# A change to a kernel

A Trainium2 kernel in Tile for eight cores. Each change is traced through the code before it is run; then its result is given, and at the end why.

## The inputs

From the reference program:

~~~python
D_MODEL = 1024
BATCH = 1
SEQ = 512
DEPTH = 2
HEAD_DIM = 64
N_HEADS_A = D_MODEL // (2 * HEAD_DIM)
N_HEADS_B = D_MODEL // (2 * HEAD_DIM)
N_KV_B = N_HEADS_B // 4
N_HEADS_C = D_MODEL // HEAD_DIM
WINDOW_B = 128
DILATION_PAIRS = ((128, 1), (512, 4), (2048, 16))
BLOCK = 128
D_FF = 4 * D_MODEL
EPS = 1e-6
EVEN_IN_WIDTH = 3 * N_HEADS_A * HEAD_DIM + N_HEADS_B * HEAD_DIM + 2 * N_KV_B * HEAD_DIM
EVEN_MIX_WIDTH = (N_HEADS_A + N_HEADS_B) * HEAD_DIM
ODD_IN_WIDTH = 3 * N_HEADS_C * HEAD_DIM + N_HEADS_C
ODD_MIX_WIDTH = N_HEADS_C * HEAD_DIM
kernel_name = "hybrid_dilated_swa_sink_fox_sqrelu"
_drawn_inputs = setup_float32
def setup_float32(seed: int = 0) -> dict:
    key = jax.random.key(0)
    ks = jax.random.split(key, 18)
    n_even = (DEPTH + 1) // 2
    n_odd = DEPTH // 2
    d = D_MODEL
    def nrm(k, shape, fan_in):
        return jax.random.normal(k, shape, jnp.float32) * fan_in ** -0.5
    def gain(k, shape):
        return 1.0 + 0.02 * jax.random.normal(k, shape, jnp.float32)
    return {
        "x": jax.random.normal(ks[0], (BATCH, SEQ, d), jnp.float32),
        "g_mix": gain(ks[1], (DEPTH, d)),
        "g_mlp": gain(ks[2], (DEPTH, d)),
        "w_in_even": nrm(ks[3], (n_even, d, EVEN_IN_WIDTH), d),
        "a_q_gain": gain(ks[4], (n_even, HEAD_DIM)),
        "a_k_gain": gain(ks[5], (n_even, HEAD_DIM)),
        "b_q_gain": gain(ks[6], (n_even, HEAD_DIM)),
        "b_k_gain": gain(ks[7], (n_even, HEAD_DIM)),
        "b_sinks": 0.5 * jax.random.normal(ks[8], (n_even, N_HEADS_B), jnp.float32),
        "w_out_even": nrm(ks[9], (n_even, EVEN_MIX_WIDTH, d), EVEN_MIX_WIDTH),
        "w_in_odd": nrm(ks[10], (n_odd, d, ODD_IN_WIDTH), d),
        "b_forget": jax.random.uniform(ks[11], (n_odd, N_HEADS_C), jnp.float32, 2.0, 6.0),
        "c_q_gain": gain(ks[12], (n_odd, HEAD_DIM)),
        "c_k_gain": gain(ks[13], (n_odd, HEAD_DIM)),
        "w_out_odd": nrm(ks[14], (n_odd, ODD_MIX_WIDTH, d), ODD_MIX_WIDTH),
        "w_up": nrm(ks[15], (DEPTH, d, D_FF), d),
        "w_down": nrm(ks[16], (DEPTH, D_FF, d), D_FF),
    }
def setup_float32(seed=0):
    import zlib
    import numpy as np
    out = dict(_drawn_inputs(seed))
    spreads = {}
    factors = {'g_mix': 4.632,
     'a_q_gain': 8.0,
     'a_k_gain': 8.0,
     'b_q_gain': 8.0,
     'b_k_gain': 8.0,
     'c_q_gain': 8.0,
     'c_k_gain': 8.0,
     'b_sinks': 64.0}
    for name, (base, spread) in spreads.items():
        noise = np.random.default_rng([zlib.crc32(name.encode()), seed]).standard_normal(out[name].shape)
        drawn = base * np.exp(spread * noise) if base else spread * noise
        out[name] = __import__('jax').numpy.asarray(drawn.astype(out[name].dtype))
    for name, factor in factors.items():
        out[name] = (out[name] * factor).astype(out[name].dtype)
    return out
def setup_inputs():
    return {k: jnp.asarray(v).astype(jnp.bfloat16) for k, v in setup_float32(0).items()}
~~~

## The kernel

This version passes the check below.

~~~python
import math
import numpy as np
import ml_dtypes
from concourse import bass, mybir
ALL = ("core_a", "core_b", "hbm")
F32 = mybir.dt.float32
BF = mybir.dt.bfloat16
FP = mybir.dt.float16
FR = mybir.dt.float32r
ALU = mybir.AluOpType
AF = mybir.ActivationFunctionType
EPS = 1e-6
NEG = -1.0e30
BIG = 3.0e38
def input_shard_spec():
    return {
        "g_mlp": (None, ALL),
        "w_out_even": (None, None, ALL),
        "w_out_odd": (None, None, ALL),
        "w_up": (None, None, ALL),
        "w_down": (None, ALL, None),
    }
def _tables():
    p = np.arange(128)[:, None]
    ta = np.full((8, 128, 512), NEG, np.float32)
    tb = np.full((8, 128, 256), NEG, np.float32)
    da = 384 + p - np.arange(512)[None, :]
    db = 128 + p - np.arange(256)[None, :]
    mult = np.zeros(da.shape)
    mult += (da >= 0) & (da <= 128)
    mult += (da >= 0) & (da % 4 == 0) & (da <= 512)
    mult += (da >= 0) & (da % 16 == 0) & (da <= 2048)
    ok = mult > 0
    okb = (db >= 0) & (db < 128)
    slopes = 2.0 ** (-8.0 * np.arange(1, 17) / 16)
    for c in range(8):
        ta[c][ok] = (np.log(np.maximum(mult, 1)) - slopes[8 + c] * da)[ok]
        tb[c][okb] = (-slopes[c] * db)[okb]
    return ta, tb
def _consts():
    c = np.zeros((128, 896), np.float32)
    c[:, 0:128] = np.eye(128)
    c[0:64, 128:192] = 1.0
    c[64:128, 192:256] = 1.0
    q, k = np.arange(128)[:, None], np.arange(128)[None, :]
    c[:, 256:384] = np.where(k > q, NEG, 0.0)
    c[:, 384:512] = np.where(q <= k, 1.0, 0.0)
    c[:, 512:896] = 1.0
    return c.astype(ml_dtypes.bfloat16)
def kernel(tc, ins, outs):
    nc = tc.nc
    out = outs[0]
    ta_np, tb_np = _tables()
    ta_d = nc.inline_tensor(ta_np, name="tab_a")
    tb_d = nc.inline_tensor(tb_np, name="tab_b")
    cst_d = nc.inline_tensor(_consts(), name="cst")
    G = [list(range(8))]
    with tc.sbuf_pool(name="sb", bufs=1) as sb, tc.psum_pool(name="ps", bufs=1) as ps:
        def T(shape, dt, name):
            return sb.tile(shape, dt, name=name)
        def W(shape, dt, tag, bufs):
            return sb.tile(shape, dt, name=tag, tag=tag, bufs=bufs)
        def mm():
            return ps.tile([128, 512], F32, name="mm", tag="mm", bufs=3)
        def sc():
            return ps.tile([128, 512], F32, name="sc", tag="sc", bufs=3)
        def tp(dt=BF):
            return ps.tile([128, 8, 128], dt, name="sc", tag="sc", bufs=3)
        def sm():
            return ps.tile([128, 512], F32, name="sm", tag="sm", bufs=2)
        x = ins["x"][0]
        xt = W([128, 4, 1024], BF, "big", 1)
        cst = T([128, 896], BF, "cst")
        rows = T([16, 128], BF, "rows")
        nc.sync.dma_start(out=rows[0:8, :], in_=ins["g_mix"][0].rearrange("(a b) -> a b", a=8))
        nc.scalar.dma_start(out=cst[:, 0:256], in_=cst_d[:, 0:256])
        for t in range(2):
            nc.scalar.dma_start(out=xt[:, t, :], in_=x[t * 128:(t + 1) * 128, :])
        nc.scalar.preload_act_table_set("natural_log_exp_and_others")
        pid = nc.sync.partition_id()
        ident = cst[:, 0:128]
        bdones = cst[:, 128:256]
        maskneg = cst[:, 256:384]
        trione = cst[:, 384:896]
        w0 = W([128, 8, 384], BF, "win", 1)
        we = ins["w_in_even"][0].rearrange("(kt p) n -> p kt n", p=128)
        kv = nc.s_assert_within(pid >> 2, 0, 1, skip_runtime_bounds_check_because="the core index is below 8")
        def load_w0(*sl):
            for lo, off in sl:
                nc.sync.dma_start(out=w0[:, :, lo:lo + 64], in_=we[:, :, bass.ds(off, 64)])
        rows2 = T([16, 128], BF, "rows2")
        sinkr = T([128, 1], BF, "sinkr")
        TA = T([128, 512], F32, "TA")
        TB = T([128, 256], F32, "TB")
        ta_src = ta_d[bass.ds(pid, 1)].rearrange("a p k -> (a p) k")
        load_w0((0, pid * 64), (64, pid * 64 + 1536))
        nc.sync.dma_start(out=rows2[2:3, :], in_=ins["g_mix"][1:2, bass.ds(pid * 128, 128)])
        load_w0((128, pid * 64 + 512), (192, kv * 64 + 2048))
        nc.sync.dma_start(out=sinkr[:], in_=ins["b_sinks"][:, bass.ds(pid, 1)].partition_broadcast(128).rearrange("p a b -> p (a b)"))
        load_w0((256, pid * 64 + 1024), (320, kv * 64 + 2176))
        nc.sync.dma_start(out=TA[:, 256:512], in_=ta_src[:, 256:512])
        nc.sync.dma_start(out=TB[:], in_=tb_d[bass.ds(pid, 1)].rearrange("a p k -> (a p) k"))
        for t in range(2, 4):
            nc.sync.dma_start(out=xt[:, t, :], in_=x[t * 128:(t + 1) * 128, :])
        nc.sync.dma_start(out=TA[:, 0:256], in_=ta_src[:, 0:256])
        nc.gpsimd.dma_start(out=rows2[0:2, :], in_=ins["g_mlp"][:, :])
        for r, (a, b) in enumerate((("a_q_gain", "b_q_gain"), ("a_k_gain", "b_k_gain"))):
            nc.gpsimd.dma_start(out=rows2[3 + r:4 + r, 0:64], in_=ins[a][:, :])
            nc.gpsimd.dma_start(out=rows2[3 + r:4 + r, 64:128], in_=ins[b][:, :])
        for r, a in enumerate(("c_q_gain", "c_k_gain")):
            nc.gpsimd.dma_start(out=rows2[5 + r:6 + r, :].rearrange("a (o n) -> a o n", o=2), in_=ins[a][:, :].rearrange("a (o n) -> a o n", o=1).to_broadcast([1, 2, 64]))
        xc = T([128, 4, 128], BF, "xc")
        nc.sync.dma_start(out=xc[:], in_=x[:, bass.ds(pid * 128, 128)].rearrange("(t p) d -> p t d", p=128))
        wo0 = T([128, 8, 128], BF, "wo0")
        woe = ins["w_out_even"][0]
        for i in range(2):
            nc.sync.dma_start(out=wo0[i * 64:(i + 1) * 64], in_=woe[i * 512:(i + 1) * 512, :].rearrange("(r p) n -> p r n", p=64))
        wu, wd = [], []
        def load_mlp(l):
            u = T([128, 8, 512], BF, "wu0") if l == 0 else W([128, 8, 512], BF, "big", 1)
            d = T([128, 4, 1024], BF, "wd0") if l == 0 else W([128, 4, 1024], BF, "big2", 1)
            wu.append(u)
            wd.append(d)
            us_, ds_ = ins["w_up"][l].rearrange("(kt p) n -> p kt n", p=128), ins["w_down"][l].rearrange("(kt p) n -> p kt n", p=128)
            nu, nd = (8, 1) if l == 0 else (2, 1)
            return [(u[:, i:i + nu, :], us_[:, i:i + nu, :]) for i in range(0, 8, nu)] + \
                [(d[:, i:i + nd, :], ds_[:, i:i + nd, :]) for i in range(0, 4, nd)]
        later = []
        def feed(ap):
            if later:
                dst, src = later.pop(0)
                nc.gpsimd.tensor_copy(dst[:, 0, 0:1], ap)
                nc.sync.dma_start(out=dst, in_=src)
        first = load_mlp(0)
        nc.sync.dma_start(out=first[0][0], in_=first[0][1])
        nc.sync.dma_start(out=cst[:, 256:896], in_=cst_d[:, 256:896])
        epsb = T([128, 1], F32, "epsb")
        nc.vector.memset(epsb[:], EPS)
        eps2b = T([128, 1], F32, "eps2b")
        nc.vector.memset(eps2b[:], EPS * EPS)
        eps8 = T([8, 128], BF, "eps8")
        nc.vector.memset(eps8[:], EPS * 64.0 / 1024.0)
        wz = T([128, 256], BF, "wz")
        nc.vector.memset(wz[:], 0.0)
        onesc = T([128, 1], BF, "onesc")
        nc.vector.memset(onesc[:], 1.0)
        ones8 = T([8, 128], F32, "ones8")
        nc.vector.memset(ones8[:], 1.0)
        NH, HT = 2, 256
        yall = [[T([128, 8, HT], FP, f"yall{l}{h}") for h in range(NH)] for l in range(2)]
        x1all = [[T([128, 8, HT], BF, f"x1all{l}{h}") for h in range(NH)] for l in range(2)]
        prt = [[T([128, 8, HT], BF, f"prt{l}{h}") for h in range(NH - l)] for l in range(2)]
        ss1 = [[T([8, HT], FR, f"ss1_{l}{h}") for h in range(NH)] for l in range(2)]
        x2all = [T([128, 8, HT], FP, f"x2all{h}") for h in range(NH)]
        ss2 = [T([8, HT], FR, f"ss2_{h}") for h in range(NH)]
        oall = T([128, 2, 8, 128], BF, "oall")
        prc = [T([128, 8, 128], BF, f"prc{c}") for c in range(2)]
        oac = [T([128, 8, 128], BF, f"oac{c}") for c in range(2)]
        shared = [t[:] for t in (*yall[0], *yall[1], *x1all[0], *x1all[1], *prt[0], *prt[1],
                                 *ss1[0], *ss1[1], *x2all, *ss2, oall, *prc, *oac)]
        with tc.collective(replica_groups=G, shared_outs=shared, sems=len(shared)) as cc:
            sems = iter(cc.sems)
            def bcast(dst, src, **kw):
                s = next(sems)
                inc = cc.remote_dma_broadcast_einops(dst[:], src[:], remote_sem=s, **kw)
                cc.wait_inc(s, inc, acquire=[dst[:]])
            wr = W([128, 8, 256], FR, "wr", 1)
            wv = [W([128, 4, 128], FR, "us", 2) for _ in range(2)]
            gc = T([128, 16], F32, "gc")
            gsm = T([128, 8], F32, "gsm")
            gq = T([128, 2], F32, "gq")
            nsink = T([128, 1], F32, "nsink")
            bdr = T([128, 128], FR, "bdr")
            ones8r = T([8, 128], FR, "ones8r")
            identf = T([128, 128], F32, "identf")
            ident16 = T([128, 128], FP, "ident16")
            xres = [T([128, HT], F32, f"xres{h}") for h in range(NH)]
            xg = [T([128, HT], F32, f"xg{h}") for h in range(NH)]
            def gains_first():
                gp = tp()
                nc.tensor.transpose(gp[:, 0, 0:8], rows[0:8, :], ident[0:8, 0:8])
                nc.vector.tensor_copy(gsm[:], gp[:, 0, 0:8])
            def fold():
                for m in range(2):
                    for kt in range(8):
                        dst = wr[:, kt, m * 128:m * 128 + 128]
                        src = w0[:, kt, m * 128:m * 128 + 128]
                        if kt == 6:
                            nc.gpsimd.tensor_scalar(dst, src, gsm[:, kt:kt + 1], None, ALU.mult)
                        elif kt == 5:
                            nc.scalar.activation(dst, src, AF.Copy, scale=gsm[:, kt:kt + 1])
                        else:
                            with tc.issue_after(marks["evd", 0, 1].ins):
                                nc.vector.tensor_scalar(dst, src, gsm[:, kt:kt + 1], None, ALU.mult)
            def fold_v(kts, eng):
                for kt in kts:
                    eng.tensor_scalar(wv[kt // 4][:, kt % 4, :], w0[:, kt, 256:384], gsm[:, kt:kt + 1], None, ALU.mult)
            def gains_rest():
                gp = tp()
                nc.tensor.transpose(gp[:, 0, 0:7], rows2[0:7, :], ident[0:7, 0:7])
                nc.vector.tensor_copy(gc[:, 8:15], gp[:, 0, 0:7])
                marks["gq"] = nc.vector.tensor_scalar(gq[:], gc[:, 11:15:2], 0.125, None, ALU.mult)
                nc.vector.tensor_scalar(nsink[:], sinkr[:], -1.0, None, ALU.mult)
            def residual(h):
                r = tp()
                for i in range(2):
                    nc.tensor.transpose(r[:, i, :], xc[:, 2 * h + i, :], ident)
                nc.vector.tensor_copy(xres[h][:], r[:, 0:2, :])
                nc.gpsimd.tensor_scalar(xg[h][:], xres[h][:], gc[:, 8:9], None, ALU.mult)
            qT = [T([128, 512], (FR, FP)[l], f"qT{l}") for l in range(2)]
            kT = [T([128, 512], (FR, FP)[l], f"kT{l}") for l in range(2)]
            V = [T([128, 4, 128], FP, f"V{l}") for l in range(2)]
            rst0 = [T([128, 2], F32, f"rst{h}") for h in range(NH)]
            e0 = [T([128, 2], BF, f"e0{h}") for h in range(NH)]
            lhi = T([128, 4, 2], BF, "lhi")
            llo = T([128, 4, 2], BF, "llo")
            xT0 = [W([128, 8, HT], FR, "big2", 1)] + [[W([128, 4, HT], FR, n, 1) for n in ("ncum", "xw")]]
            marks = {}
            held = []
            def prep_t(h):
                for i in range(2):
                    for g in range(2):
                        p = ps.tile([128, 8, 128], BF, name="mm", tag="mm", bufs=3) if h == 0 and i + g == 2 else tp()
                        for k in range(4):
                            nc.tensor.transpose(p[:, 4 * i + k, :], xt[:, 2 * h + i, (4 * g + k) * 128:(4 * g + k + 1) * 128], ident)
                        dst = xT0[0][:, 4 * g:4 * g + 4, :] if h == 0 else xT0[1][g][:]
                        dst = dst[:, :, i * 128:(i + 1) * 128]
                        src = p[:, 4 * i:4 * i + 4, :]
                        if g == 0:
                            if h == 1:
                                with tc.issue_after(marks["ps"].ins):
                                    nc.vector.tensor_copy(dst, src)
                            else:
                                marks["evd", h, i] = nc.vector.tensor_copy(dst, src)
                        else:
                            marks["ev", h] = nc.scalar.copy(dst, src)
                        yield
            def prep_s(h):
                ssx = T([128, 2], F32, f"ssx{h}")
                for i in range(2):
                    junk = W([128, 8, HT], BF, "snd", 2)[:, 0:4, :].rearrange("p a b -> p (a b)")
                    m = None if h == i == 0 else marks["ev", 0] if h == 0 else marks["act", 1, 1] if i == 0 else marks["pt"]
                    if m is None:
                        nc.scalar.activation(junk, xt[:, 2 * h + i, :], AF.Square, accum_out=ssx[:, i:i + 1])
                    else:
                        with tc.issue_after(m.ins):
                            nc.scalar.activation(junk, xt[:, 2 * h + i, :], AF.Square, accum_out=ssx[:, i:i + 1])
                    yield
                nc.vector.tensor_scalar(e0[h][:], ssx[:], EPS / 16.0, 64.0 * EPS * EPS, ALU.mult, ALU.add)
                nc.scalar.activation(rst0[h][:], ssx[:], AF.Ln, bias=epsb[:], scale=1.0 / 1024)
                nc.scalar.activation(rst0[h][:], rst0[h][:], AF.Exp, scale=-0.5)
            def qkv(l, h, xT, w):
                def xk(kt, ts=slice(0, HT)):
                    return xT[kt // 4][:, kt % 4, ts] if l == 0 and h == 1 else xT[:, kt, ts]
                def wvk(kt):
                    return wv[kt // 4][:, kt % 4, :] if l == 0 else w[0][:, kt, 256:256 + nv]
                nv = 128 if l == 0 else 130
                qk = [mm(), mm()]
                vv = mm()
                sq = W([128, 512], FR, "sq", 2)
                rs = W([128, 512], F32, "rs", 2)
                hs = slice(2 * h, 2 * h + 2)
                v3 = vv[:, 0:2 * nv].rearrange("p (i n) -> p i n", i=2)
                if l == 1:
                    sb8 = T([8, HT], BF, f"sb8{h}")
                    rv = T([128, 2], F32, f"rv{h}")
                def proj(m):
                    n = 0
                    for pi, wp in enumerate(w):
                        for kt in range(8):
                            nc.tensor.matmul(qk[m][:, 0:HT], wp[:, kt, m * 128:(m + 1) * 128], xk(kt),
                                             start=kt == 0 and pi == 0, stop=kt == 7 and pi == len(w) - 1)
                            n += 1
                            if n % (2 + 2 * l) == 0:
                                yield
                    marks["sq", l, h, m] = nc.scalar.activation(sq[:, m * HT:(m + 1) * HT], qk[m][:, 0:HT], AF.Square)
                def vals():
                    for i in range(2):
                        for kt in range(8):
                            nc.tensor.matmul(vv[:, i * nv:(i + 1) * nv], xk(kt, slice(i * 128, (i + 1) * 128)), wvk(kt), start=kt == 0, stop=kt == 7)
                        yield
                    if l == 0 and h == 0:
                        nc.vector.tensor_scalar(V[0][:, 0, :], v3[:, 0, :], rst0[0][:, 0:1], None, ALU.mult)
                        nc.scalar.activation(V[0][:, 1, :], v3[:, 1, :], AF.Copy, scale=rst0[0][:, 1:2])
                    elif l == 0:
                        for i in range(2):
                            nc.vector.tensor_scalar(V[0][:, 2 * h + i, :], v3[:, i, :], rst0[h][:, i:i + 1], None, ALU.mult)
                def norm(m):
                    ms = sm()
                    cs = slice(m * HT, (m + 1) * HT)
                    nc.tensor.matmul(ms[:, 0:HT], bdr[:], sq[:, cs], start=True, stop=False)
                    if l == 0:
                        for i in range(2):
                            nc.tensor.matmul(ms[:, i * 128:(i + 1) * 128], e0[h][:, i:i + 1].to_broadcast([128, 128]), ident, start=False, stop=i == 1)
                    else:
                        nc.tensor.matmul(ms[:, 0:HT], eps8[:], sb8[:], start=False, stop=True)
                    nc.scalar.activation(rs[:, cs], ms[:, 0:HT], AF.Ln, bias=eps2b[:] if l == 1 else 0.0, scale=1.0 / 64)
                    marks["act", 1 + h + 2 * l, m] = nc.scalar.activation(rs[:, cs], rs[:, cs], AF.Exp, scale=-0.5)
                    if m == 0:
                        marks["q", l, h] = nc.vector.scalar_tensor_tensor(qT[l][:, h * HT:(h + 1) * HT], qk[0][:, 0:HT], gq[:, l:l + 1], rs[:, 0:HT], ALU.mult, ALU.mult)
                    else:
                        marks["dve", 1 + 2 * (h + l)] = nc.vector.scalar_tensor_tensor(kT[l][:, h * HT:(h + 1) * HT], qk[1][:, 0:HT], gc[:, 12 + 2 * l:13 + 2 * l], rs[:, HT:512], ALU.mult, ALU.mult)
                def gate_rs():
                    rp = sm()
                    for i in range(2):
                        nc.tensor.matmul(rp[:, i:i + 1], ss2[h][:, i * 128:(i + 1) * 128], ones8r[:, 0:1], start=True, stop=True)
                    nc.scalar.activation(rv[:], rp[:, 0:2], AF.Ln, bias=epsb[:], scale=1.0 / 1024)
                    nc.scalar.activation(rv[:], rv[:], AF.Exp, scale=-0.5)
                def gate_vals():
                    z = T([128, 2, 2], F32, f"z{h}")
                    for i in range(2):
                        nc.vector.scalar_tensor_tensor(z[:, i, :], v3[:, i, 128:130], rv[:, i:i + 1], bfr[:], ALU.mult, ALU.add)
                    az = T([128, 2, 2], F32, f"az{h}")
                    nc.vector.scalar_tensor_tensor(az[:], z[:], -1.0, z[:], ALU.mult, ALU.min)
                    nc.scalar.activation(az[:], az[:], AF.Exp)
                    nc.scalar.activation(az[:], az[:], AF.Ln, bias=1.0)
                    lf = T([128, 2, 2], F32, f"lf{h}")
                    nc.vector.scalar_tensor_tensor(lhi[:, hs, :], z[:], 0.0, az[:], ALU.min, ALU.subtract)
                    nc.vector.scalar_tensor_tensor(lf[:], z[:], 0.0, az[:], ALU.min, ALU.subtract)
                    nc.vector.tensor_tensor(llo[:, hs, :], lf[:], lhi[:, hs, :], ALU.subtract)
                    for i in range(2):
                        nc.scalar.activation(V[1][:, 2 * h + i, :], v3[:, i, 0:128], AF.Copy, scale=rv[:, i:i + 1])
                def cumsum():
                    for hd in range(2):
                        cp = mm()
                        lo = h * HT
                        for j in range(2):
                            src = trione[:, 0:HT - j * 128]
                            for part in (lhi, llo):
                                nc.tensor.matmul(cp[:, j * 128:HT], part[:, 2 * h + j, hd:hd + 1].to_broadcast([128, 128]), src,
                                                 start=j == 0 and part is lhi, stop=j == 1 and part is llo)
                        if h == 0:
                            marks["ncum"] = nc.scalar.mul(ncum[:, hd, 0:HT], cp[:, 0:HT], -1.0)
                        else:
                            nc.scalar.activation(ncum[:, hd, lo:lo + HT], cp[:, 0:HT], AF.Identity, scale=-1.0, bias=ncum[:, hd, lo - 1:lo])
                        yield
                if l == 0:
                    yield from proj(0)
                    yield from proj(1)
                    norm(0)
                    vg = vals()
                    if h == 1:
                        next(vg)
                    norm(1)
                    yield
                    yield from vg
                else:
                    yield from proj(0)
                    pk = proj(1)
                    next(pk)
                    yield
                    if h == 1:
                        yield from pk
                    nc.gpsimd.tensor_copy(sb8[:], ss2[h][:])
                    norm(0)
                    yield
                    yield from pk
                    gate_rs()
                    vg = vals()
                    next(vg)
                    yield
                    norm(1)
                    yield from vg
                    gate_vals()
                    yield
                    yield from cumsum()
            ybf = [[T([128, HT], FP, f"ybf{l}{h}") for h in range(NH)] for l in range(2)]
            def softmax(l, t, hd, n, s, bias, sink):
                nm = f"{l}{t}{hd}"
                S = W([128, 520], F32, "S", 3)
                neg = T([128, 1], F32, "neg" + nm)
                P = W([128, 520], FP, "P", 4)
                den = T([128, 1], F32, "den" + nm)
                if sink:
                    nc.gpsimd.tensor_copy(S[:, n:n + 1], nsink[:])
                marks["ttr", nm] = nc.vector.tensor_tensor_reduce(S[:, 0:n], s[:, 0:n], bias, -1.0, nsink[:] if sink else BIG, ALU.add, ALU.min, neg[:])
                ne = n + (1 if sink else 0)
                marks["exp"] = nc.scalar.activation(P[:, 0:ne], S[:, 0:ne], AF.Exp, bias=neg[:], scale=-1.0, accum_out=den[:])
                nc.vector.reciprocal(den[:], den[:])
                marks["ps"] = nc.vector.tensor_scalar(P[:, 0:n], P[:, 0:n], den[:], None, ALU.mult)
                return P
            def attn(l, h):
                yp = sm()
                blocks, todo = [], []
                for i in range(2):
                    t = 2 * h + i
                    ts = slice(t * 128, (t + 1) * 128)
                    for hd in range(2):
                        j0 = max(t - 1, 0) if (l == 0 and hd == 1) else 0
                        n = (t + 1 - j0) * 128
                        ph = slice(hd * 64, hd * 64 + 64)
                        s = mm() if l == 1 and i + hd == 2 else sc()
                        nc.tensor.matmul(s[:, 0:n], qT[l][ph, ts], kT[l][ph, j0 * 128:(t + 1) * 128], start=True, stop=l == 0)
                        if l == 1:
                            nc.tensor.matmul(s[:, n - 128:n], ident, maskneg, start=False, stop=True)
                            bias = ncum[:, hd, 0:n]
                        elif hd == 0:
                            bias = TA[:, (3 - t) * 128:512]
                        else:
                            bias = TB[:, 256 - n:256]
                        todo.append((i, hd, j0, n // 128, (l, t, hd, n, s, bias, l == 0 and hd == 1)))
                        def soft():
                            i_, hd_, j_, n_, args = todo.pop(0)
                            blocks.append((i_, hd_, j_, n_, softmax(*args)))
                        if l == 0 or len(blocks) + len(todo) == 4:
                            while todo:
                                soft()
                        yield
                        if l == 1 and len(todo) == 3:
                            soft()
                prev = None
                def pv():
                    i, hd, j0, nb, PT = prev
                    ph = slice(hd * 64, hd * 64 + 64)
                    for b in range(nb):
                        nc.tensor.matmul(yp[ph, i * 128:(i + 1) * 128], V[l][:, j0 + b, ph], PT[:, b, :], start=b == 0, stop=b == nb - 1)
                for bi, (i, hd, j0, nb, P) in enumerate(blocks):
                    PT = W([128, 4, 128], FP, "PT", 4)
                    p = tp(FP)
                    for b in range(nb):
                        nc.tensor.transpose(p[:, b, :], P[:, b * 128:(b + 1) * 128], ident16[:])
                    if bi % 2 == 0:
                        nc.vector.tensor_copy(PT[:, 0:nb, :], p[:, 0:nb, :])
                    else:
                        marks["pt"] = nc.scalar.copy(PT[:, 0:nb, :], p[:, 0:nb, :])
                    yield
                    if prev is not None:
                        pv()
                    prev = (i, hd, j0, nb, PT)
                yield
                pv()
                nc.vector.tensor_copy(ybf[l][h][:], yp[:, 0:HT])
                bcast(yall[l][h], ybf[l][h], repeat="R p f -> S p R f")
                yield
            x1 = [[T([128, HT], F32, f"x1_0{h}")[:] for h in range(NH)]]
            r2 = [[T([128, HT], F32, "r2_00")[:]], []]
            def stats(src, dst, ny=2, after=None):
                s2 = W([128, HT], BF, "s2", 2)
                if after is None:
                    nc.scalar.activation(s2[:], src, AF.Square)
                else:
                    with tc.issue_after(after.ins):
                        nc.scalar.activation(s2[:], src, AF.Square)
                for _ in range(ny):
                    yield
                sp = sm()
                nc.tensor.matmul(sp[0:1, 0:HT], onesc[:], s2[:], start=True, stop=True)
                sr = W([1, HT], dst.dtype, "sr", 2)
                nc.scalar.copy(sr[:], sp[0:1, 0:HT])
                bcast(dst, sr, repeat="R p f -> S (R p) f")
                yield
            def regain(h):
                nc.gpsimd.tensor_scalar(xg[h][:], xres[h][:], gc[:, 9:10], None, ALU.mult)
            def outproj(l, h):
                op = mm() if h == 0 else sc()
                for r in range(8):
                    nc.tensor.matmul(op[:, 0:HT], wo[l][:, r, :], yall[l][h][:, r, :], start=r == 0, stop=r == 7)
                pay = T([128, HT], BF, f"pay{l}{h}")
                nc.vector.scalar_tensor_tensor(pay[:], op[:, 0:HT], gc[:, 8 + l:9 + l], xg[h][:], ALU.mult, ALU.add)
                bcast(x1all[l][h], pay, repeat="R p f -> S p R f")
                if h == 0:
                    yield
                nc.vector.tensor_tensor(x1[l][h], op[:, 0:HT], xres[h][:], ALU.add)
                yield from stats(x1[l][h], ss1[l][h], 4)
            def rstd2(l, h):
                sp = sm()
                nc.tensor.matmul(sp[:, 0:HT], ones8r[:], ss1[l][h][:], start=True, stop=True)
                nc.scalar.activation(r2[l][h], sp[:, 0:HT], AF.Ln, bias=epsb[:], scale=1.0 / 1024)
                nc.scalar.activation(r2[l][h], r2[l][h], AF.Exp, scale=-1.0)
            def mlp_up(l, h, us):
                for mp in range(2):
                    u = mm()
                    for m in range(2):
                        for kt in range(8):
                            mi = 2 * mp + m
                            nc.tensor.matmul(u[:, m * HT:(m + 1) * HT], wu[l][:, kt, mi * 128:(mi + 1) * 128], x1all[l][h][:, kt, :], start=kt == 0, stop=kt == 7)
                            if kt % 4 == 3:
                                yield
                    ur = W([128, 512], FP, "ur", 2)
                    nc.scalar.activation(ur[:], u[:], AF.Relu)
                    nc.vector.tensor_tensor(us[:, 2 * mp:2 * mp + 2, :].rearrange("p a b -> p (a b)"), ur[:], ur[:], ALU.mult)
                    feed(ur[:, 0:1])
            def mlp(l, h):
                us = W([128, 4, HT], BF, "us", 2)
                yield from mlp_up(l, h, us)
                snd = W([128, 8, HT], BF, "snd", 2)
                ds = [mm(), mm()]
                def down(d, mi, kts):
                    m = mi % 2
                    for kt in kts:
                        nc.tensor.matmul(d[:, m * HT:(m + 1) * HT], wd[l][:, kt, mi * 128:(mi + 1) * 128], us[:, kt, :], start=kt == 0 and (m == 0 or mi > 3), stop=kt == 3 and (m == 1 or mi > 3))
                for mp in range(2):
                    down(ds[mp], 2 * mp, (0, 1))
                    down(ds[mp], 2 * mp + 1, (0, 1))
                    yield
                for mp in range(4):
                    if mp == 2:
                        rstd2(l, h)
                    if mp < 2:
                        d = ds[mp]
                        down(d, 2 * mp, (2, 3))
                        down(d, 2 * mp + 1, (2, 3))
                        yield
                    else:
                        d = mm()
                        for m in range(2):
                            down(d, 2 * mp + m, range(4))
                            yield
                    dst = snd[:, 2 * mp:2 * mp + 2, :].rearrange("p a b -> p (a b)")
                    if mp % 2 == 0:
                        nc.vector.tensor_copy(dst, d[:])
                    else:
                        nc.scalar.copy(dst, d[:])
                    if mp < 3:
                        feed(dst[:, 0:1])
                bcast(prt[l][h], snd, rearrange="R p S f -> S p R f")
            def mlp_last():
                us = W([128, 4, HT], BF, "us", 2)
                yield from mlp_up(1, 1, us)
                for c in range(2):
                    snd = W([128, 8, HT], BF, "snd", 2)
                    def down(d, q, kts):
                        for kt in kts:
                            nc.tensor.matmul(d[:], us[:, kt, c * 128:(c + 1) * 128], wd[1][:, kt, q * 512:(q + 1) * 512], start=kt == 0, stop=kt == 3)
                    ds = [mm(), mm()] if c == 0 else []
                    for q, d in enumerate(ds):
                        down(d, q, (0, 1))
                        yield
                    for q in range(2):
                        d = ds[q] if c == 0 else mm()
                        if c == 1:
                            down(d, q, (0, 1))
                            yield
                        down(d, q, (2, 3))
                        yield
                        dst = snd[:, 2 * q:2 * q + 2, :].rearrange("p a b -> p (a b)")
                        nc.vector.tensor_copy(dst[:, 0:256], d[:, 0:256])
                        nc.scalar.copy(dst[:, 256:512], d[:, 256:512])
                    bcast(prc[c], snd[:, 0:4, :].rearrange("p a (b f) -> p (a b) f", f=128), rearrange="R p S f -> S p R f")
            rlast = T([128, 2], F32, "rlast")
            def rstd_last():
                sp = sm()
                for c in range(2):
                    nc.tensor.matmul(sp[:, c:c + 1], ss1[1][1][:, c * 128:(c + 1) * 128], ones8r[:, 0:1], start=True, stop=True)
                nc.scalar.activation(rlast[:], sp[:, 0:2], AF.Ln, bias=epsb[:], scale=1.0 / 1024)
                nc.scalar.activation(rlast[:], rlast[:], AF.Exp, scale=-1.0)
            def turn():
                p = sc()
                for c in range(2):
                    nc.tensor.transpose(p[:, c * 128:(c + 1) * 128], x1[1][1][:, c * 128:(c + 1) * 128], identf[:])
                nc.scalar.copy(x1t[:].rearrange("p a b -> p (a b)"), p[:, 0:HT])
            def fin_last(c):
                sp = sm()
                for r in range(8):
                    nc.tensor.matmul(sp[:, 0:128], ident, prc[c][:, r, :], start=r == 0, stop=r == 7)
                ob = T([128, 128], BF, f"obc{c}")
                nc.vector.scalar_tensor_tensor(ob[:], sp[:, 0:128], rlast[:, c:c + 1], x1t[:, c, :], ALU.mult, ALU.add)
                bcast(oac[c], ob, repeat="R p f -> S p R f")
                nc.sync.dma_start(out=out[0, HT + c * 128:HT + (c + 1) * 128, :], in_=oac[c][:].rearrange("p r f -> p (r f)"))
            def fin(l, h):
                if l == 0:
                    x1g = W([128, HT], F32, "x1g", 1)
                    nc.scalar.activation(x1g[:], x1[0][h], AF.Copy, scale=gc[:, 10:11])
                    r2g = W([128, HT], F32, "r2g", 1)
                    nc.scalar.activation(r2g[:], r2[0][h], AF.Copy, scale=gc[:, 10:11])
                sp = sm()
                for r in range(8):
                    nc.tensor.matmul(sp[:, 0:HT], ident, prt[l][h][:, r, :], start=r == 0, stop=r == 7)
                tmp = W([128, HT], F32, "tmp", 2)
                if l == 0:
                    nc.vector.tensor_tensor(tmp[:], sp[:, 0:HT], r2g[:], ALU.mult)
                    pay = T([128, HT], FP, f"pay2{h}")
                    nc.vector.tensor_tensor(pay[:], tmp[:], x1g[:], ALU.add)
                    bcast(x2all[h], pay, repeat="R p f -> S p R f")
                    if h == 1:
                        yield
                    tmp2 = W([128, HT], F32, "tmp", 2)
                    if h == 1:
                        with tc.issue_after(marks["ttr", "101"].ins):
                            nc.vector.tensor_tensor(tmp2[:], sp[:, 0:HT], r2[0][h], ALU.mult)
                    else:
                        nc.vector.tensor_tensor(tmp2[:], sp[:, 0:HT], r2[0][h], ALU.mult)
                    nc.vector.tensor_tensor(xres[h][:], tmp2[:], x1[0][h], ALU.add)
                    yield from stats(xres[h][:], ss2[h], 4 - 3 * h, marks.get("ncum"))
                    return
                nc.vector.tensor_tensor(tmp[:], sp[:, 0:HT], r2[l][h], ALU.mult)
                ob = T([128, HT], BF, f"ob{h}")
                nc.vector.tensor_tensor(ob[:], tmp[:], x1[1][h], ALU.add)
                yield
                yield
                p = tp()
                for i in range(2):
                    nc.tensor.transpose(p[:, i, :], ob[:, i * 128:(i + 1) * 128], ident)
                ot = T([128, 2, 128], BF, f"ot{h}")
                nc.vector.tensor_copy(ot[:], p[:, 0:2, :])
                bcast(oall, ot, repeat="R p t f -> S p t R f")
                nc.sync.dma_start(out=out[0, h * HT:(h + 1) * HT, :].rearrange("(t p) d -> p t d", p=128),
                                  in_=oall[:].rearrange("p t r f -> p t (r f)"))
            w1 = W([128, 8, 386], BF, "win", 1)
            wodd = ins["w_in_odd"][0].rearrange("(kt p) n -> p kt n", p=128)
            bfr = T([128, 2], BF, "bfr")
            wo1 = T([128, 8, 128], BF, "wo1")
            wo = [wo0, wo1]
            def run(g, n=10 ** 6):
                for _ in range(n):
                    if next(g, True):
                        return
            def weave(main, bg, n=1):
                for _ in main:
                    run(bg, n)
            def chain(*gs):
                for g in gs:
                    yield from g
            def each(f, *a):
                f(*a)
                yield
            def warm(n, pool=sm):
                p = pool()
                for _ in range(n):
                    nc.tensor.matmul(p[:, 0:256], wz[:, 0:128], wz[:], start=True, stop=True)
            with tc.manual_schedule(engines={mybir.EngineType.PE}):
                warm(8)
                gains_first()
                warm(4)
                run(prep_t(0))
                run(prep_s(0))
                warm(7)
                nc.vector.tensor_copy(bdr[:], bdones)
                nc.vector.tensor_copy(ones8r[:], ones8[:])
                nc.vector.tensor_copy(identf[:], ident)
                nc.vector.tensor_copy(ident16[:], ident)
                fold()
                for s in range(3):
                    nc.sync.dma_start(out=w1[:, :, s * 128:(s + 1) * 128], in_=wodd[:, :, bass.ds(pid * 128 + s * 1024, 128)])
                nc.sync.dma_start(out=w1[:, :, 384:386], in_=wodd[:, :, bass.ds(pid * 2 + 3072, 2)])
                last = nc.sync.dma_start(out=bfr[:], in_=ins["b_forget"][:, bass.ds(pid * 2, 2)].partition_broadcast(128).rearrange("p a b -> p (a b)"))
                g = qkv(0, 0, xT0[0], [wr])
                run(g, 8)
                gains_rest()
                fold_v((5, 6, 7), nc.gpsimd)
                with tc.issue_after(marks["gq"].ins):
                    fold_v(range(5), nc.vector)
                run(g, 1)
                warm(8)
                ss = prep_s(1)
                run(ss, 1)
                a0 = attn(0, 0)
                run(a0, 4)
                run(g)
                run(prep_t(1))
                for _ in range(4):
                    warm(2, mm)
                    run(a0, 1)
                warm(1, mm)
                run(a0)
                run(ss)
                bg = qkv(0, 1, xT0[1], [wr])
                run(bg, 9)
                residual(0)
                for dst, src in first[1:]:
                    nc.gpsimd.tensor_copy(dst[:, 0, 0:1], ybf[0][0][:, 0:1])
                    nc.sync.dma_start(out=dst, in_=src)
                woo = ins["w_out_odd"][0].rearrange("(kt p) n -> p kt n", p=128)
                later.extend([(wo1[:, i:i + 4, :], woo[:, i:i + 4, :]) for i in (0, 4)] + load_mlp(1))
                o0 = outproj(0, 0)
                run(o0, 1)
                run(bg)
                ncum = W([128, 2, 512], F32, "ncum", 1)
                xw = W([128, 4, HT], F32, "xw", 1)
                x1.append([xw[:, 0, :], xw[:, 1, :]])
                r2[0].append(xw[:, 2, :])
                r2[1].append(xw[:, 3, :])
                a1 = attn(0, 1)
                run(a1, 2)
                run(o0, 1)
                run(a1, 2)
                warm(10, mm)
                m0 = mlp(0, 0)
                run(a1, 1)
                run(m0, 1)
                run(a1, 1)
                run(m0, 1)
                run(a1, 1)
                run(m0, 1)
                run(a1, 1)
                run(m0, 1)
                run(a1, 1)
                run(m0, 1)
                run(a1)
                run(m0, 1)
                run(o0)
                residual(1)
                run(m0, 3)
                weave(outproj(0, 1), m0)
                run(m0)
                m1 = mlp(0, 1)
                run(m1, 8)
                weave(fin(0, 0), m1)
                run(m1)
                g = qkv(1, 0, x2all[0], [w1])
                run(g, 8)
                regain(0)
                f = fin(0, 1)
                run(f, 1)
                a0 = attn(1, 0)
                run(a0, 3)
                run(g)
                run(a0, 1)
                run(f, 1)
                warm(6, mm)
                bg = qkv(1, 1, x2all[1], [w1])
                run(a0, 1)
                run(bg, 1)
                run(a0, 1)
                run(bg, 1)
                run(a0, 1)
                run(f)
                run(bg, 1)
                run(a0, 1)
                run(a0, 1)
                run(bg, 1)
                run(a0)
                run(bg, 2)
                o0 = outproj(1, 0)
                run(bg, 1)
                run(o0, 1)
                run(bg, 1)
                regain(1)
                a1 = attn(1, 1)
                run(a1, 2)
                run(bg)
                run(a1, 1)
                run(o0, 1)
                run(a1, 1)
                warm(4, mm)
                m0 = mlp(1, 0)
                run(m0, 3)
                run(a1, 2)
                run(m0, 1)
                run(a1, 2)
                run(m0, 1)
                run(a1)
                run(m0, 1)
                run(o0)
                run(m0, 3)
                weave(outproj(1, 1), m0)
                run(m0)
                m1 = mlp_last()
                run(m1, 8)
                f = fin(1, 0)
                run(f, 1)
                run(m1, 2)
                run(f)
                x1t = W([128, 2, 128], F32, "wr", 1)
                rstd_last()
                turn()
                run(m1)
                fin_last(0)
                warm(12)
                fin_last(1)
~~~

## The check

Each version is built for the chip and then run in the instruction-level simulator with its race detector on. The run must end, and the outputs must be finite and agree with the reference within bounds. A version can fail by a data race, a semaphore race, a deadlock, NaN or inf, wrong values, a read of memory that it has not written, or a refusal by the build. The simulator fills memory that was never written with NaN and refuses most reads of bytes that still belong to an earlier tile. Tile gives a tile its slot at its first write; tiles of one tag take their slots in the order in which the code first writes them, while other ready work may be reordered; a deadlock over slots is found when the kernel is built. The race detector takes semaphore waits and drains, with what follows from them, as order. Queue order serves between TensorE's matmuls and transposes, except in the row-tile case below; on another engine it does not order a compute instruction's write after an earlier compute instruction's read, whatever the distance. It also counts as data races, when nothing orders them, two engines on one PSUM bank and 32-partition quadrant, reads included; two matmuls from different row tiles of one tiling mode into one bank and quadrant; and two Pool instructions in which different Q7 cores both read or both write the same 16 partitions, the cores being counted from each operand's start partition. A wait on an engine's compute instruction covers its earlier compute instructions. Most reads of SBUF or PSUM bytes last written under another tensor's name are refused, padding included.

## Change 1, to the kernel above

~~~diff
--- before.py
+++ after.py
@@ -187,7 +187,7 @@
                         src = w0[:, kt, m * 128:m * 128 + 128]
                         if kt == 6:
                             nc.gpsimd.tensor_scalar(dst, src, gsm[:, kt:kt + 1], None, ALU.mult)
-                        elif kt == 5:
+                        elif kt == 5 or kt == 4 and m == 1:
                             nc.scalar.activation(dst, src, AF.Copy, scale=gsm[:, kt:kt + 1])
                         else:
                             with tc.issue_after(marks["evd", 0, 1].ins):
@@ -220,18 +220,17 @@
             def prep_t(h):
                 for i in range(2):
                     for g in range(2):
-                        p = ps.tile([128, 8, 128], BF, name="mm", tag="mm", bufs=3) if h == 0 and i + g == 2 else tp()
+                        p = ps.tile([128, 8, 128], BF, name="mm", tag="mm", bufs=3) if h == 1 or i + g == 2 else tp()
                         for k in range(4):
                             nc.tensor.transpose(p[:, 4 * i + k, :], xt[:, 2 * h + i, (4 * g + k) * 128:(4 * g + k + 1) * 128], ident)
                         dst = xT0[0][:, 4 * g:4 * g + 4, :] if h == 0 else xT0[1][g][:]
                         dst = dst[:, :, i * 128:(i + 1) * 128]
                         src = p[:, 4 * i:4 * i + 4, :]
-                        if g == 0:
-                            if h == 1:
-                                with tc.issue_after(marks["ps"].ins):
-                                    nc.vector.tensor_copy(dst, src)
-                            else:
-                                marks["evd", h, i] = nc.vector.tensor_copy(dst, src)
+                        if h == 1:
+                            with tc.issue_after(marks["pt", (g + 1) % 2].ins):
+                                marks["ev1", g] = (nc.scalar.copy if g else nc.vector.tensor_copy)(dst, src)
+                        elif g == 0:
+                            marks["evd", h, i] = nc.vector.tensor_copy(dst, src)
                         else:
                             marks["ev", h] = nc.scalar.copy(dst, src)
                         yield
@@ -239,7 +238,7 @@
                 ssx = T([128, 2], F32, f"ssx{h}")
                 for i in range(2):
                     junk = W([128, 8, HT], BF, "snd", 2)[:, 0:4, :].rearrange("p a b -> p (a b)")
-                    m = None if h == i == 0 else marks["ev", 0] if h == 0 else marks["act", 1, 1] if i == 0 else marks["pt"]
+                    m = None if h == i == 0 else marks["ev", 0] if h == 0 else marks["act", 1, 1] if i == 0 else marks["ev1", 1]
                     if m is None:
                         nc.scalar.activation(junk, xt[:, 2 * h + i, :], AF.Square, accum_out=ssx[:, i:i + 1])
                     else:
@@ -296,10 +295,14 @@
                         nc.tensor.matmul(ms[:, 0:HT], eps8[:], sb8[:], start=False, stop=True)
                     nc.scalar.activation(rs[:, cs], ms[:, 0:HT], AF.Ln, bias=eps2b[:] if l == 1 else 0.0, scale=1.0 / 64)
                     marks["act", 1 + h + 2 * l, m] = nc.scalar.activation(rs[:, cs], rs[:, cs], AF.Exp, scale=-0.5)
-                    if m == 0:
-                        marks["q", l, h] = nc.vector.scalar_tensor_tensor(qT[l][:, h * HT:(h + 1) * HT], qk[0][:, 0:HT], gq[:, l:l + 1], rs[:, 0:HT], ALU.mult, ALU.mult)
-                    else:
-                        marks["dve", 1 + 2 * (h + l)] = nc.vector.scalar_tensor_tensor(kT[l][:, h * HT:(h + 1) * HT], qk[1][:, 0:HT], gc[:, 12 + 2 * l:13 + 2 * l], rs[:, HT:512], ALU.mult, ALU.mult)
+                    def scale():
+                        if m == 0:
+                            marks["q", l, h] = nc.vector.scalar_tensor_tensor(qT[l][:, h * HT:(h + 1) * HT], qk[0][:, 0:HT], gq[:, l:l + 1], rs[:, 0:HT], ALU.mult, ALU.mult)
+                        else:
+                            marks["dve", 1 + 2 * (h + l)] = nc.vector.scalar_tensor_tensor(kT[l][:, h * HT:(h + 1) * HT], qk[1][:, 0:HT], gc[:, 12 + 2 * l:13 + 2 * l], rs[:, HT:512], ALU.mult, ALU.mult)
+                    if l == h == 0:
+                        return scale
+                    scale()
                 def gate_rs():
                     rp = sm()
                     for i in range(2):
@@ -337,11 +340,20 @@
                 if l == 0:
                     yield from proj(0)
                     yield from proj(1)
-                    norm(0)
                     vg = vals()
-                    if h == 1:
-                        next(vg)
-                    norm(1)
+                    if h == 0:
+                        f0 = norm(0)
+                        gains_rest()
+                        fold_v((5, 6, 7), nc.gpsimd)
+                        fold_v(range(5), nc.vector)
+                        f1 = norm(1)
+                        f0()
+                        f1()
+                    else:
+                        norm(0)
+                        yield
+                        norm(1)
+                    next(vg)
                     yield
                     yield from vg
                 else:
@@ -389,7 +401,7 @@
                         j0 = max(t - 1, 0) if (l == 0 and hd == 1) else 0
                         n = (t + 1 - j0) * 128
                         ph = slice(hd * 64, hd * 64 + 64)
-                        s = mm() if l == 1 and i + hd == 2 else sc()
+                        s = mm() if i + hd == 2 and (l == 1 or h == 0) else sc()
                         nc.tensor.matmul(s[:, 0:n], qT[l][ph, ts], kT[l][ph, j0 * 128:(t + 1) * 128], start=True, stop=l == 0)
                         if l == 1:
                             nc.tensor.matmul(s[:, n - 128:n], ident, maskneg, start=False, stop=True)
@@ -420,9 +432,9 @@
                     for b in range(nb):
                         nc.tensor.transpose(p[:, b, :], P[:, b * 128:(b + 1) * 128], ident16[:])
                     if bi % 2 == 0:
-                        nc.vector.tensor_copy(PT[:, 0:nb, :], p[:, 0:nb, :])
+                        marks["pt", 1] = nc.vector.tensor_copy(PT[:, 0:nb, :], p[:, 0:nb, :])
                     else:
-                        marks["pt"] = nc.scalar.copy(PT[:, 0:nb, :], p[:, 0:nb, :])
+                        marks["pt", 0] = nc.scalar.copy(PT[:, 0:nb, :], p[:, 0:nb, :])
                     yield
                     if prev is not None:
                         pv()
@@ -452,7 +464,7 @@
             def regain(h):
                 nc.gpsimd.tensor_scalar(xg[h][:], xres[h][:], gc[:, 9:10], None, ALU.mult)
             def outproj(l, h):
-                op = mm() if h == 0 else sc()
+                op = mm() if h == 0 and l == 1 else sc()
                 for r in range(8):
                     nc.tensor.matmul(op[:, 0:HT], wo[l][:, r, :], yall[l][h][:, r, :], start=r == 0, stop=r == 7)
                 pay = T([128, HT], BF, f"pay{l}{h}")
@@ -635,28 +647,25 @@
                 nc.sync.dma_start(out=w1[:, :, 384:386], in_=wodd[:, :, bass.ds(pid * 2 + 3072, 2)])
                 last = nc.sync.dma_start(out=bfr[:], in_=ins["b_forget"][:, bass.ds(pid * 2, 2)].partition_broadcast(128).rearrange("p a b -> p (a b)"))
                 g = qkv(0, 0, xT0[0], [wr])
-                run(g, 8)
-                gains_rest()
-                fold_v((5, 6, 7), nc.gpsimd)
-                with tc.issue_after(marks["gq"].ins):
-                    fold_v(range(5), nc.vector)
-                run(g, 1)
-                warm(8)
+                run(g, 9)
+                warm(4)
                 ss = prep_s(1)
                 run(ss, 1)
                 a0 = attn(0, 0)
                 run(a0, 4)
                 run(g)
-                run(prep_t(1))
-                for _ in range(4):
-                    warm(2, mm)
+                for _ in range(3):
                     run(a0, 1)
-                warm(1, mm)
+                    warm(2)
+                run(a0, 1)
+                pt = prep_t(1)
+                run(pt, 2)
                 run(a0)
+                residual(0)
+                run(pt, 2)
                 run(ss)
                 bg = qkv(0, 1, xT0[1], [wr])
                 run(bg, 9)
-                residual(0)
                 for dst, src in first[1:]:
                     nc.gpsimd.tensor_copy(dst[:, 0, 0:1], ybf[0][0][:, 0:1])
                     nc.sync.dma_start(out=dst, in_=src)
@@ -664,14 +673,15 @@
                 later.extend([(wo1[:, i:i + 4, :], woo[:, i:i + 4, :]) for i in (0, 4)] + load_mlp(1))
                 o0 = outproj(0, 0)
                 run(o0, 1)
+                run(bg, 1)
+                a1 = attn(0, 1)
+                run(a1, 2)
                 run(bg)
                 ncum = W([128, 2, 512], F32, "ncum", 1)
                 xw = W([128, 4, HT], F32, "xw", 1)
                 x1.append([xw[:, 0, :], xw[:, 1, :]])
                 r2[0].append(xw[:, 2, :])
                 r2[1].append(xw[:, 3, :])
-                a1 = attn(0, 1)
-                run(a1, 2)
                 run(o0, 1)
                 run(a1, 2)
                 warm(10, mm)
~~~

### Trace

1. The diff in order.
   - `fold`: kt 4 of m 1 moves from VectorE to ScalarE; writes `wr`, reads `w0` and `gsm`.
   - `prep_t`: for h=1 all four `p` tiles come from tag mm instead of sc; the copies follow `marks["pt", 1]` or `marks["pt", 0]`, and set `marks["ev1", g]`.
   - `prep_s`: the last mark becomes `marks["ev1", 1]`.
   - `norm`: the q/k scaling becomes a closure, returned when l = h = 0.
   - `qkv`, l=0: `gains_rest` and `fold_v` move inside; yields and the first `vals` group move.
   - `attn`: block (1,1) of layer 0, half 0 takes mm.
   - PT copies set two keyed marks. `outproj(0,0)` takes sc instead of mm.
   - Run list: new counts, `residual(0)` earlier, `attn(0,1)` started before the second value group.

2. `elif kt == 5 or kt == 4 and m == 1:` parses as 5, or (4 and m=1). Of 16 slices, ScalarE writes (0,5), (1,5), (1,4); GpSimd writes kt 6; VectorE writes the rest. Every slice is written once. The ScalarE form, Copy with a `[128,1]` scale, is legal on SBUF. It reads `gsm` and `w0`, both produced earlier. Losing the `issue_after` removes an ordering preference only, since xT and `wr` do not share bytes.

3. Does the closure use the right `m`? Each `norm(m)` call has its own `m`, `rs` slice and `scale`. With l=h=0 the trip is `f0 = norm(0)`, `gains_rest()`, both folds, `f1 = norm(1)`, `f0()`, `f1()`. `f0` reads `gq`, which `gains_rest` has written; `f1` reads `gc[:, 12:13]`, inside the `gc[:, 8:15]` write. For other l, h, `scale()` is called on the spot. No use precedes its producer.

4. Yield counts for `qkv(0, 0, ...)`: each `proj` yields after n = 2, 4, 6, 8, so eight in all. `run(g, 9)`: the ninth step finishes `sq` for m 1, does both norms, the folds and `next(vg)`, then yields. The values read `wv` after all eight `fold_v` writes are traced. `run(g)` later does group i=1 and the evacuation of both V blocks. Could group 1's start flag spoil group 0? It clears the bank's written bits, as the Trainium skill's PSUM page says, but not data; group 0 is complete by then and receives no further addition. Safe.

5. For `qkv(0, 1, ...)`: step nine does `norm(0)` and yields; `run(bg, 1)` does `norm(1)` and value group 0; only then `run(a1, 2)` makes scores with t=2, which need `kT` columns up to 384 and `qT` columns 256 to 384. Both are traced before. V blocks 2 and 3 are written in `run(bg)`, before the first `pv` of a1, which lies beyond its four score steps. No early read.

6. PSUM slots at the start, tags mm 3, sc 3, sm 2. PE order is manual, so a deadlock needs a tile whose release waits on later PE work.
   - mm: #1 prep_t(0), #2 and #3 `qk`, #4 `vv`, #5 score (1,1).
   - #4 takes a slot freed by the ScalarE copy of #1. #5 needs a `qk` freed by `sq` and `f0`/`f1`; the score reads those outputs anyway. `vv` stays held meanwhile, leaving two slots, enough.
   - sc: `gains_rest` #5, then scores #6, #7, #8, then PT tiles #9 to #12, each waiting on `tensor_tensor_reduce` or a PT copy of an earlier tile.
   - sm: norms #4, #5; `warm(4)` waits for an Ln that needs nothing later.
   No cycle here.

7. The loop of three: trip 1 runs transposes for block 0; trip 2 block 1; trip 3 runs `pv` for block 0, which first writes `yp`, and block 2's transposes. Each `warm(2)` then uses the other sm slot: `yp` holds one, the warm tile has no reader. The fourth `run(a0, 1)` does `pv` of block 1 and block 3's transposes. The final `run(a0)` does the last two `pv` and the copy to `ybf`. Two slots suffice.

8. `prep_t(1)` now: do the marks exist, and on the right engine? Four PT copies are traced before it: bi 0 and 2 set `("pt", 1)` on VectorE, bi 1 and 3 set `("pt", 0)` on ScalarE. g=0 uses key (0+1)%2 = 1 and VectorE; g=1 uses key 0 and ScalarE. They match. The marked copies depend on transposes earlier on PE, so mm #6 to #9 are freed without later PE work; #8 and #9 need slots freed by these copies or by `vv` and #5. No loop.

9. `prep_s(1)`, i=0, follows `marks["act", 1, 1]`, set in `norm(1)` of l=h=0, key 1+0+0. i=1 runs in `run(ss)` after the last two `prep_t` steps, so `marks["ev1", 1]` exists and is a ScalarE instruction. `e0[1]` and `rst0[1]` are then traced before `qkv(0, 1)` reads them. No remaining line reads the bare `marks["pt"]`.

10. `residual(0)` moves ahead of the h=1 transposes. It reads `xc` and `gc[:, 8:9]`, written by then, and uses one sc tile that VectorE evacuates. `outproj(0, 0)` reads `xg[0]` afterwards. Fine.

11. `outproj(0, 0)` in sc: `op` is held from `run(o0, 1)` until the `x1` add in the next `run(o0, 1)`. Between them come only sc scores (0,0) and (0,1) of a1: three tiles, three slots. The next scores come after the `x1` add is traced, and it waits on no later PE instruction. Is a fourth sc tile taken in that span? `run(bg)` uses mm for values and no `tp()`. The margin is exact but sufficient. In mm, `warm(10, mm)` and the MLP have one tile fewer to compete with.

12. PSUM races. Score (1,1) uses rows 64 to 127 and now shares an mm bank over time with full-row matmuls. The bank's earlier tile is `qk`, read by ScalarE and VectorE before release, so the write is ordered by a wait; the next user waits on the score's VectorE read. The two row tiles of adjacent scores lie in different live tiles, hence different banks. Each h=1 `p` has one reader engine. Tile serializes the V[0] evacuation by two engines in one bank.

13. SBUF tags. `us`: the `wv` pair is last read in `run(bg)`, before MLP (0,0) starts. `ncum` and `xw`: the old xT tiles are last read in `run(bg)` too, and their successors are created after it. `snd`: junk tiles have only their writer. `P` and `PT`, four slots each: a1 starts after all of a0's transposes and `pv`. `rs`, two slots, serves one tile per half. Broadcast order among `ybf`, `pay` and `sr` is unchanged, so semaphores pair as before.

14. Weighing: every moved read has its producer traced first, and operands keep legal engines. The riskiest access is `op` in sc beside a1's first two scores, three tiles in three slots; `nc.vector.tensor_tensor(x1[l][h], op[:, 0:HT], xres[h][:], ALU.add)`, traced before the third score, closes it. No fault was found; the forecast is a pass.

Verdict before the run: it passes the check (chance of passing: 90 in 100).

### Result

The version passed the check.

## Why change 1 passed

A near version read memory that it had not written, or went out of bounds:

~~~text
concourse.bass_interp.WorkerFailure: Worker process crashed during simulation: 1 (exit code 1), 2 (exit code 1), 3 (exit code 1), 4 (exit code 1), 5 (exit code 1), 6 (exit code 1), 7 (exit code 1), 8 (exit code 1)
Worker 1 raised RuntimeError: Attempt to read data for sbuf tensor gq_188 (id: 53) accessed memory that's uninitialized
(The other workers' errors are in this exception's `raised`, and on stderr.)
~~~

From that version to this one (the hunks that bear on the fault; 6 others are left out):

~~~diff
--- before.py
+++ after.py
@@ -296,8 +296,12 @@
                     nc.scalar.activation(rs[:, cs], ms[:, 0:HT], AF.Ln, bias=eps2b[:] if l == 1 else 0.0, scale=1.0 / 64)
                     marks["act", 1 + h + 2 * l, m] = nc.scalar.activation(rs[:, cs], rs[:, cs], AF.Exp, scale=-0.5)
-                    if m == 0:
-                        marks["q", l, h] = nc.vector.scalar_tensor_tensor(qT[l][:, h * HT:(h + 1) * HT], qk[0][:, 0:HT], gq[:, l:l + 1], rs[:, 0:HT], ALU.mult, ALU.mult)
-                    else:
-                        marks["dve", 1 + 2 * (h + l)] = nc.vector.scalar_tensor_tensor(kT[l][:, h * HT:(h + 1) * HT], qk[1][:, 0:HT], gc[:, 12 + 2 * l:13 + 2 * l], rs[:, HT:512], ALU.mult, ALU.mult)
+                    def scale():
+                        if m == 0:
+                            marks["q", l, h] = nc.vector.scalar_tensor_tensor(qT[l][:, h * HT:(h + 1) * HT], qk[0][:, 0:HT], gq[:, l:l + 1], rs[:, 0:HT], ALU.mult, ALU.mult)
+                        else:
+                            marks["dve", 1 + 2 * (h + l)] = nc.vector.scalar_tensor_tensor(kT[l][:, h * HT:(h + 1) * HT], qk[1][:, 0:HT], gc[:, 12 + 2 * l:13 + 2 * l], rs[:, HT:512], ALU.mult, ALU.mult)
+                    if l == h == 0:
+                        return scale
+                    scale()
                 def gate_rs():
                     rp = sm()
@@ -337,10 +341,18 @@
                     yield from proj(0)
                     yield from proj(1)
-                    norm(0)
                     vg = vals()
-                    if h == 1:
-                        yield
-                        next(vg)
-                    norm(1)
+                    if h == 0:
+                        f0 = norm(0)
+                        gains_rest()
+                        fold_v((5, 6, 7), nc.gpsimd)
+                        fold_v(range(5), nc.vector)
+                        f1 = norm(1)
+                        f0()
+                        f1()
+                    else:
+                        norm(0)
+                        yield
+                        norm(1)
+                    next(vg)
                     yield
                     yield from vg
@@ -637,8 +649,5 @@
                 g = qkv(0, 0, xT0[0], [wr])
                 run(g, 9)
-                gains_rest()
-                fold_v((5, 6, 7), nc.gpsimd)
-                fold_v(range(5), nc.vector)
-                warm(8)
+                warm(4)
                 ss = prep_s(1)
                 run(ss, 1)
~~~

The change could most easily break at the first read of `gq`. `run(g, 9)` now carries `qkv(0, 0, ...)` past its eight projection yields and through both norms; the unchanged kernel stopped with `run(g, 8)`, called `gains_rest()`, then took the ninth step.

The lines that keep it right are in `qkv`: `f0 = norm(0)`, `gains_rest()`, the two `fold_v` calls, `f1 = norm(1)`, `f0()`, `f1()`. `norm` returns the closure `scale`, so the scaling that reads `gq[:, l:l + 1]`, and the one that reads `gc[:, 12 + 2 * l:13 + 2 * l]`, are traced after `gains_rest` has written them. `next(vg)` likewise follows the folds that write `wv`.

The near version had `run(g, 9)` too, but scaled inside `norm` and called `gains_rest()` after that run. Its query scaling was traced before any write of `gq`, so no dependency existed to hold it back. The message names that tensor: `gq_188` "accessed memory that's uninitialized". The only instruction in the code that reads `gq` is the `scalar_tensor_tensor` for `qT`.

The deciding rule comes from the code and the message: in straight code, unless the kernel adds the dependency itself, Tile makes a read wait for a write only if that write is already traced.

On a chip. No chip run of this version is shown, and a pass in the simulator leaves that open.

The trace in hindsight. Step 3 decided it: it walked `f0`, `gains_rest()`, `f1`, `f0()`, `f1()` and placed the `gq` write before its read, the very point where the near version failed. Step 4's nine-step count supports it.

Step 10 is false in "`residual(0)` moves ahead of the h=1 transposes": `run(pt, 2)` precedes it, so two of the four `prep_t(1)` groups come first. Step 7 is false in "Each `warm(2)` then uses the other sm slot: `yp` holds one": `yp` is first written in trip 3, so that holds for one of the three. Neither alters the finding.

The pass settles the slot doubts of steps 6, 8 and 11. Step 14 ranked `op` riskiest, whereas the near version fell at `gq`.

To carry over. When a generator is run further before a setup call that used to stand between its steps, check for each operand read in the added steps that its write is traced earlier, and see whether a deferred closure or a moved call restores that order.
